# A change to a kernel

A Trainium2 kernel in Tile for eight cores. Each change is traced through the code before it is run; then its result is given, and at the end why.

## The inputs

From the reference program:

~~~python
D_MODEL = 1024
BATCH = 1
SEQ = 512
DEPTH = 2
GRID_W = 64
NA_WIN_ROWS = 8
NA_WIN_COLS = 16
NA_HEADS = 16
NA_HEAD_DIM = D_MODEL // NA_HEADS
MLA_HEADS = 16
MLA_Q_RANK = 384
MLA_KV_RANK = 256
MLA_NOPE = 64
MLA_ROPE = 32
MLA_V = 64
ROPE_BASE = 10000.0
Q_BLOCK = 128
PLE_DIM = 256
EPS = 1e-6
N_MIXERS = 2
N_A = (DEPTH + 1) // 2
N_B = DEPTH // 2
kernel_name = "hybrid_natten_mla_encoder"
_drawn_inputs = setup_float32
def setup_float32(seed: int = 0) -> dict:
    key = jax.random.key(0)
    ks = jax.random.split(key, 20)
    f32 = jnp.float32
    def w(k, shape, fan_in):
        return jax.random.normal(k, shape, f32) * fan_in ** -0.5
    def gain(k, shape):
        return 1.0 + 0.05 * jax.random.normal(k, shape, f32)
    na_in = 4 * NA_HEADS * NA_HEAD_DIM
    mla_in = MLA_Q_RANK + MLA_KV_RANK + MLA_ROPE + MLA_HEADS * MLA_V
    return {
        "x": jax.random.normal(ks[0], (BATCH, SEQ, D_MODEL), f32),
        "p": jax.random.normal(ks[1], (DEPTH, BATCH, SEQ, PLE_DIM), f32),
        "norm_g": gain(ks[2], (DEPTH, D_MODEL)),
        "na_w_in": w(ks[3], (N_A, D_MODEL, na_in), D_MODEL),
        "na_rpb": 0.1 * jax.random.normal(ks[4], (N_A, NA_HEADS, 2 * NA_WIN_ROWS - 1, 2 * NA_WIN_COLS - 1), f32),
        "na_w_out": w(ks[5], (N_A, NA_HEADS * NA_HEAD_DIM, D_MODEL), NA_HEADS * NA_HEAD_DIM),
        "mla_w_in": w(ks[6], (N_B, D_MODEL, mla_in), D_MODEL),
        "mla_q_norm": gain(ks[7], (N_B, MLA_Q_RANK)),
        "mla_w_qb": w(ks[8], (N_B, MLA_Q_RANK, MLA_HEADS * (MLA_NOPE + MLA_ROPE)), MLA_Q_RANK),
        "mla_kv_norm": gain(ks[9], (N_B, MLA_KV_RANK)),
        "mla_w_kvb": w(ks[10], (N_B, MLA_KV_RANK, MLA_HEADS * (MLA_NOPE + MLA_V)), MLA_KV_RANK),
        "mla_w_out": w(ks[11], (N_B, MLA_HEADS * MLA_V, D_MODEL), MLA_HEADS * MLA_V),
        "ple_norm": gain(ks[12], (DEPTH, D_MODEL)),
        "ple_w_gate": w(ks[13], (DEPTH, D_MODEL, D_MODEL), D_MODEL),
        "ple_w_proj": w(ks[14], (DEPTH, PLE_DIM, D_MODEL), PLE_DIM),
        "final_norm": gain(ks[15], (D_MODEL,)),
    }
def setup_float32(seed=0):
    import zlib
    import numpy as np
    out = dict(_drawn_inputs(seed))
    spreads = {}
    factors = {'norm_g': 6.554, 'na_rpb': 8.0, 'mla_q_norm': 8.0, 'mla_kv_norm': 8.0, 'ple_norm': 99.981}
    for name, (base, spread) in spreads.items():
        noise = np.random.default_rng([zlib.crc32(name.encode()), seed]).standard_normal(out[name].shape)
        drawn = base * np.exp(spread * noise) if base else spread * noise
        out[name] = __import__('jax').numpy.asarray(drawn.astype(out[name].dtype))
    for name, factor in factors.items():
        out[name] = (out[name] * factor).astype(out[name].dtype)
    return out
def setup_inputs():
    return {k: jnp.asarray(v).astype(jnp.bfloat16) for k, v in setup_float32(0).items()}
~~~

## The kernel

This version passes the check below.

~~~python
import numpy as np
from concourse import mybir
import concourse.bass as bass
BF = mybir.dt.bfloat16
F32 = mybir.dt.float32
F16 = mybir.dt.float16
F32R = mybir.dt.float32r
A = mybir.AluOpType
ACTF = mybir.ActivationFunctionType
AX = mybir.AxisListType
ET = mybir.EngineType
GROUPS = [list(range(8))]
EPS = 1e-6
SC = 96.0 ** -0.5
def input_shard_spec():
    c8 = ("core_a", "core_b", "hbm")
    return {
        "p": (None, None, c8, None),
        "na_rpb": (None, c8, None, None),
        "mla_w_qb": (None, None, c8),
        "mla_w_kvb": (None, None, c8),
    }
ALIAS = {
    "xall": "xT", "wo1": "wr", "wg1": "xw",
    "h1": "h0", "hp1": "hp", "th1": "gs", "t3": "t1", "x2": "hpg", "jk2": "t2",
    "sz1": "zs", "z1t": "zth", "ph1": "rB", "ob": "th", "hg1": "hg",
    "q1_0": "qz0", "q1_1": "qz1", "k1_0": "kTp", "k1_1": "zf", "v1": "vTp", "go": "gz",
    "oall": "wcl", "kraw0": "rBq", "kraw1": "dhi", "D": "BM", "pj1": "wk4",
}
def _tables():
    import ml_dtypes
    bf = ml_dtypes.bfloat16
    ident = np.eye(128, dtype=np.float32)
    rev = ident[::-1].copy()
    mask = np.zeros((128, 3, 32), np.float32)
    for ti, b in enumerate((0, 1, 3)):
        for pr in range(128):
            col = 16 * b + 15 - pr % 16
            st = min(max(col - 8, 0), 48)
            for cc in range(32):
                kc = 16 * b - 8 + cc
                if not (st <= kc < st + 16):
                    mask[pr, ti, cc] = -1e9
    pos = np.arange(512, dtype=np.float32)
    inv = (1.0 / (10000.0 ** (np.arange(0, 32, 2, dtype=np.float32) / 32))).astype(np.float32)
    ang = pos[:, None] * inv[None, :]
    c, s = np.cos(ang).T, np.sin(ang).T
    cs = np.concatenate([c, c, -s, s], 0)
    cs = (np.concatenate([cs, cs], 0) / 16).astype(np.float32)
    bfc = np.concatenate([ident, rev, mask.reshape(128, 96)], 1).astype(bf)
    c32 = np.concatenate([c, c], 0)
    s32 = np.concatenate([-s, s], 0)
    csk = np.stack([np.tile(c32, (4, 1)), np.tile(s32, (4, 1))], 1).astype(np.float32)
    return bfc, cs, csk
def kernel(tc, ins, outs):
    nc = tc.nc
    bfc_np, cs_np, csk_np = _tables()
    bfc_d = nc.inline_tensor(bfc_np, name="bfc")
    cs_d = nc.inline_tensor(cs_np, name="csd")
    csk_d = nc.inline_tensor(csk_np, name="cskd")
    out = outs[0]
    sync, act, dve, pool, pe = nc.sync, nc.scalar, nc.vector, nc.gpsimd, nc.tensor
    def after(inst, dep):
        tc.add_manual_dep(inst.ins, dep.ins.name,
                          mybir.DependencyInfo(mybir.DependencyClass.Sync, mybir.DependencyReason.DATA), reason="gate")
    with tc.sbuf_pool(name="sb", bufs=1) as P, tc.psum_pool(name="ps", bufs=1) as PS, \
            tc.manual_schedule(engines={ET.PE, ET.DVE, ET.Activation, ET.Pool, ET.SP}):
        def T(shape, dt, name, bufs=1):
            return P.tile(shape, dt, name=name, tag=ALIAS.get(name, name), bufs=bufs)
        def ptile(tag, bufs):
            return lambda shape, name, dt=F32: PS.tile(shape, dt, name=name, tag=tag, bufs=bufs)
        mmps, tpps, sps, smps = ptile("mm", 2), ptile("tp", 2), ptile("s", 2), ptile("sm", 2)
        wz = T([128, 512], BF, "warm")
        dve.memset(wz[:], 0.0)
        one1 = T([1, 1], F32, "one1")
        dve.memset(one1[:], 1.0)
        rpT = T([128, 2, 249], BF, "rpT")
        dve.memset(rpT[:], 0.0)
        epst = T([128, 1], F32, "epst")
        dve.memset(epst[:], EPS)
        dum = T([1, 1], F32, "dum")
        def table(func):
            act.activation(dum[:], one1[:], func)
        table(ACTF.Sqrt)
        def warm(n, ps=None, cols=512):
            if ps is None:
                ps = smps([128, 512], "fill")
            for _ in range(n):
                pe.matmul(ps[:, 0:cols], lhsT=wz[:, 0:128], rhs=wz[:, 0:cols], start=True, stop=True)
        x = ins["x"][0]
        bfc = T([128, 352], BF, "bfc")
        xw = T([128, 8192], BF, "xw")
        xt = [xw[:, 1024 * t:1024 * t + 1024] for t in range(4)]
        wb = [xw[:, 4096 + 1024 * j:5120 + 1024 * j].rearrange("p (k n) -> p k n", k=8) for j in range(4)]
        grow = T([37, 128], BF, "grow")
        sync.dma_start(out=xt[0], in_=x[0:128, :])
        sync.dma_start(out=bfc[:], in_=bfc_d[:, :])
        sync.dma_start(out=grow[0:16, :], in_=ins["norm_g"].rearrange("i (k p) -> (i k) p", p=128))
        for t in range(1, 4):
            sync.dma_start(out=xt[t], in_=x[128 * t:128 * t + 128, :])
        pid = sync.partition_id()
        w_in = ins["na_w_in"][0].rearrange("(k p) n -> p k n", p=128)
        rpb = ins["na_rpb"]
        def window(h, a, n, b, m, lo, hi):
            sync.dma_start(out=rpT[16 * a + b:16 * (a + n - 1) + b + m, h, lo:hi],
                           in_=bass.AP(rpb, 465 * h - 8 + 31 * a + b + lo, [[31, n], [1, m], [1, hi - lo]]))
        for j in range(4):
            for s in range(2):
                sync.dma_start(out=wb[j][:, 4 * s:4 * s + 4, :],
                               in_=w_in[:, 4 * s:4 * s + 4, bass.ds(pid * 128 + 1024 * j, 128)])
            if j == 1:
                window(0, 1, 7, 0, 16, 0, 249)
                window(1, 0, 7, 0, 16, 0, 249)
                window(0, 0, 1, 0, 8, 8, 249)
                window(0, 0, 1, 8, 8, 0, 249)
                window(1, 7, 1, 0, 8, 0, 249)
                window(1, 7, 1, 8, 8, 0, 241)
        xo = T([64, 1024], BF, "xo")
        sync.dma_start(out=xo[:], in_=x[bass.ds(pid * 64, 64), :])
        po = T([64, 2, 256], BF, "po")
        sync.dma_start(out=po[:], in_=ins["p"][:, 0].rearrange("i t c -> t i c"))
        sync.dma_start(out=grow[16:32, :], in_=ins["ple_norm"].rearrange("i (k p) -> (i k) p", p=128))
        sync.dma_start(out=grow[32:35, :], in_=ins["mla_q_norm"][0].rearrange("(k p) -> k p", p=128))
        sync.dma_start(out=grow[35:37, :], in_=ins["mla_kv_norm"][0].rearrange("(k p) -> k p", p=128))
        def loadw(src, kt, n, name, split, gate=None):
            t = T([128, kt, n], BF, name)
            v = src.rearrange("(k p) n -> p k n", p=128)
            st = kt // split
            for s in range(split):
                i = sync.dma_start(out=t[:, s * st:(s + 1) * st, :], in_=v[:, s * st:(s + 1) * st, :])
                if gate is not None and s == 0:
                    after(i, gate)
            return t
        w1v = ins["mla_w_in"][0].rearrange("(k p) n -> p k n", p=128)
        pj0 = loadw(ins["ple_w_proj"][0], 2, 1024, "pj0", 2)
        wkr = T([128, 8, 32], BF, "wkr")
        sync.dma_start(out=wkr[:], in_=w1v[:, :, 640:672])
        wo0 = loadw(ins["na_w_out"][0], 8, 1024, "wo0", 8)
        wg0 = T([128, 8, 1024], BF, "wg0")
        wg0v = ins["ple_w_gate"][0].rearrange("(k p) n -> p k n", p=128)
        NG = 5
        for s in range(NG):
            sync.dma_start(out=wg0[:, s, :], in_=wg0v[:, s, :])
        idb, rev = bfc[:, 0:128], bfc[:, 128:256]
        maskc = bfc[:, 256:352].rearrange("p (t c) -> p t c", t=3)
        warm(5)
        gps = smps([128, 16], "gps", BF)
        pe.transpose(gps[:], grow[0:16, :], idb[0:16, 0:16])
        gT0 = T([128, 16], F32, "gT0")
        dve.tensor_copy(gT0[:], gps[:])
        zf = T([128, 640], F32, "zf")
        qz = [T([128, 512], F32R, f"qz{h}") for h in range(2)]
        kTp = T([128, 8, 80], F32R, "kTp")
        vTp = T([128, 5, 8, 16], F16, "vTp")
        id16 = T([128, 128], F16, "id16")
        ones16 = T([128, 128], F16, "ones16")
        idf = T([128, 128], F32, "idf")
        onesf = T([128, 128], F32, "onesf")
        onesr = T([128, 128], F32R, "onesr")
        pool.memset(zf[:], 0.0)
        pool.memset(ones16[:], 1.0)
        pool.memset(onesf[:], 1.0)
        pool.tensor_copy(qz[0][64:128, :], zf[64:128, 0:512])
        pool.tensor_copy(qz[1][0:64, :], zf[0:64, 0:512])
        pool.tensor_copy(kTp[:].rearrange("p a b -> p (a b)"), zf[:])
        pool.memset(vTp[:], 0.0)
        pool.tensor_copy(onesr[:], onesf[:])
        pool.tensor_copy(id16[:], idb)
        pool.tensor_copy(idf[:], idb)
        ss = T([128, 4], F32, "ss")
        xT = T([128, 8, 512], F32R, "xT")
        wra = T([128, 4, 8, 128], F32R, "wr")
        wr = [wra[:, j] for j in range(4)]
        qp = mmps([128, 512], "qp")
        rhi = T([128, 4], F32R, "rhi")
        rlo = T([128, 4], F32R, "rlo")
        for t in range(4):
            jk = T([128, 1024], BF, "junk", bufs=2)
            act.activation(jk[:], xt[t], ACTF.Square, accum_out=ss[:, t:t + 1])
            tp = tpps([128, 8, 128], f"xtp{t}", BF)
            for k in range(8):
                pe.transpose(tp[:, k, :], xt[t][:, 128 * k:128 * k + 128], idb)
            if t in (1, 2):
                warm(2, qp)
            for lo, hi in (((0, 4), (4, 8)) if t == 0 else ((0, 8),)):
                dve.tensor_tensor(xT[:, lo:hi, 128 * t:128 * t + 128], tp[:, lo:hi],
                                  gT0[:, lo:hi].unsqueeze(2).broadcast_to([128, hi - lo, 128]), A.mult)
        rt = T([128, 4], F32, "rt")
        act.activation(rt[:], ss[:], ACTF.Sqrt, scale=1.0 / 1024, bias=epst[:])
        table(ACTF.Exp)
        rstd = T([128, 4], F32, "rstd")
        dve.reciprocal(rstd[:], rt[:])
        dve.tensor_copy(rhi[:], rstd[:])
        dve.tensor_tensor(rlo[:], rstd[:], rhi[:], A.subtract)
        dhi = T([128, 4, 128], F32R, "dhi")
        dlo = T([128, 4, 128], F32R, "dlo")
        for d, r in ((dhi, rhi), (dlo, rlo)):
            dve.tensor_tensor(d[:], idf[:].unsqueeze(1).broadcast_to([128, 4, 128]),
                              r[:].unsqueeze(2).broadcast_to([128, 4, 128]), A.mult)
        BM = T([128, 3, 2, 2, 8, 16], BF, "BM")
        def bias_mask(ty):
            for h in range(2):
                base = rpT[:, h, :]
                for hf in range(2):
                    tv = bass.AP(base.tensor, base.offset + 16 * hf, [list(base.ap[0]), [31, 8], [1, 16]])
                    pool.tensor_tensor(BM[:, ty, h, hf], tv,
                                       maskc[:, ty, 16 * hf:16 * hf + 16].unsqueeze(1).broadcast_to([128, 8, 16]), A.add)
        for j in (0, 1):
            for k4 in range(4):
                pool.tensor_copy(wr[j][:, 2 * k4:2 * k4 + 2, :], wb[j][:, 2 * k4:2 * k4 + 2, :])
        bias_mask(0)
        for k4 in range(4):
            pool.tensor_copy(wr[3][:, 2 * k4:2 * k4 + 2, :], wb[3][:, 2 * k4:2 * k4 + 2, :])
        bias_mask(1)
        bias_mask(2)
        def proj(ps, j, ks=range(8), lo=0, hi=512):
            for k in ks:
                pe.matmul(ps[:, lo:hi], lhsT=wr[j][:, k, :], rhs=xT[:, k, lo:hi], start=(k == 0), stop=(k == 7))
        proj(qp, 0, lo=0, hi=256)
        proj(qp, 0, lo=256, hi=512)
        kp = mmps([128, 512], "kp")
        proj(kp, 1, range(0, 3))
        rBp = smps([128, 512], "rBp")
        for e, d in enumerate((dhi, dlo)):
            pe.matmul(rBp[:], lhsT=onesr[:], rhs=d[:].rearrange("p t c -> p (t c)"), start=(e == 0), stop=(e == 1))
        rBq = T([128, 512], F32, "rBq")
        act.mul(rBq[:], rBp[:], 0.125)
        rB = T([128, 512], F32, "rB")
        act.copy(rB[:], rBp[:])
        for k2 in range(2):
            act.copy(wr[2][:, 4 * k2:4 * k2 + 4, :], wb[2][:, 4 * k2:4 * k2 + 4, :])
        r3d = rB[:].rearrange("p (r c) -> p r c", r=8)
        proj(kp, 1, range(3, 8))
        vp = mmps([128, 512], "vp")
        def qevac(h):
            sl = slice(64 * h, 64 * h + 64)
            dve.tensor_tensor(qz[h][sl].rearrange("p (b r c) -> p b r c", b=4, r=8),
                              qp[sl, :].rearrange("p (r b c) -> p b r c", r=8, b=4),
                              rBq[sl, :].rearrange("p (r b c) -> p b r c", r=8, b=4), A.mult)
        qevac(0)
        qevac(1)
        dve.tensor_tensor(kTp[:, :, 8:72], kp[:].rearrange("p (r c) -> p r c", r=8), r3d, A.mult)
        gps2 = smps([128, 37], "gps2", BF)
        pe.transpose(gps2[:], grow[:], idb[0:37, 0:37])
        gT = T([128, 37], F32, "gT")
        dve.tensor_copy(gT[:], gps2[:])
        xop = tpps([128, 8, 64], "xop", BF)
        for k in range(8):
            pe.transpose(xop[:, k, :], xo[:, 128 * k:128 * k + 128], idb[0:64, 0:64])
        xoT = T([128, 8, 64], F16, "xoT")
        act.copy(xoT[:], xop[:])
        ptp = tpps([128, 2, 2, 64], "ptp", BF)
        for i in range(2):
            for k in range(2):
                pe.transpose(ptp[:, i, k, :], po[:, i, 128 * k:128 * k + 128], idb[0:64, 0:64])
        pT = T([128, 2, 2, 64], BF, "pT")
        dve.tensor_copy(pT[:], ptp[:])
        CL = 0.125
        gTc = T([128, 5], F32, "gTc")
        dve.tensor_scalar(gTc[:], gT[:, 32:37], CL, None, A.mult)
        def gB_tile(c0, name):
            t = T([128, 8, 64], F16, name)
            pool.tensor_copy(t[:], gT[:, c0:c0 + 8].unsqueeze(2).broadcast_to([128, 8, 64]))
            return t
        pleB0 = gB_tile(16, "pleB0")
        g1B = gB_tile(8, "g1B")
        wk4 = T([128, 8, 2, 128], BF, "wk4")
        for (o, n, sc) in ((0, 32, 0), (128, 16, 16), (144, 16, 0)):
            wk4v = wk4[:].rearrange("p k m (e c) -> p k m e c", e=4)
            pool.tensor_copy(wk4v[:, :, o // 128, :, o % 128:o % 128 + n],
                             wkr[:, :, sc:sc + n].unsqueeze(2).broadcast_to([128, 8, 4, n]))
        pair = T([128, 64], F32, "pair")
        pool.tensor_tensor(pair[:], idf[:, 0:64], idf[:, 64:128], A.add)
        pleB1 = gB_tile(24, "pleB1")
        csx = T([128, 2, 512], F32, "csx")
        pool.memset(csx[0:64, 0, :], 1.0 / 16)
        pool.memset(csx[64:128, 1, :], 1.0 / 16)
        NP = ((0, 64), (64, 0))
        selz = T([128, 2, 128], F32, "selz")
        selb = T([128, 2, 128], F32R, "selb")
        pool.memset(selz[:], 0.0)
        for h in range(2):
            n0, p0 = NP[h]
            pool.memset(selz[0:64, h, n0:n0 + 64], 1.0)
            pool.memset(selz[64:128, h, p0:p0 + 64], 1.0)
        pool.tensor_copy(selb[:], selz[:])
        Ss, nms, Pms, dis = {}, {}, {}, {}
        def na_s(b):
            S = (sps if b < 2 else smps)([128, 2, 256], f"S{b}")
            for h in range(2):
                pe.matmul(S[:, h, :], lhsT=rev, rhs=BM[:, (0, 1, 1, 2)[b], h].rearrange("p a b c -> p (a b c)"), start=True, stop=False)
                pe.matmul(S[:, h, :], lhsT=qz[h][:, 128 * b:128 * b + 128],
                          rhs=kTp[:, :, 16 * b:16 * b + 32].rearrange("p r (f c) -> p f r c", f=2), start=False, stop=True)
            Ss[b] = S
        def na_soft(b):
            nm = T([128, 2], F32, "nm", bufs=2)
            dve.tensor_reduce(nm[:], Ss[b][:], AX.X, A.max, negate=True)
            Pm = T([128, 2, 256], F16, "Pm", bufs=2)
            rs = T([128, 2], F32, "rs", bufs=2)
            for h in range(2):
                act.activation(Pm[:, h, :], Ss[b][:, h, :], ACTF.Exp, bias=nm[:, h:h + 1], scale=1.0, accum_out=rs[:, h:h + 1])
            Pms[b], nms[b] = Pm, rs
        def na_norm(b):
            ri = T([128, 2], F32, "ri", bufs=2)
            dve.reciprocal(ri[:], nms[b][:])
            di = T([128, 2, 128], F16, "di", bufs=2)
            dve.tensor_tensor(di[:], id16[:].unsqueeze(1).broadcast_to([128, 2, 128]),
                              ri[:].unsqueeze(2).broadcast_to([128, 2, 128]), A.mult)
            dis[b] = di
        def na_tr(b):
            tp = tpps([128, 2, 2, 128], f"ptp{b}")
            for h in range(2):
                for hf in range(2):
                    pe.matmul(tp[:, h, hf, :], lhsT=Pms[b][:, h, 128 * hf:128 * hf + 128], rhs=dis[b][:, h, :], start=True, stop=True)
            return tp
        def na_pt(tp):
            PT = T([128, 2, 2, 128], F16, "PT", bufs=2)
            act.copy(PT[:], tp[:])
            return PT
        gz = T([128, 512], F16, "gz")
        def na_o(b, PT):
            OT = OTs[b] if b in OTs else (mmps if b < 2 else sps)([128, 128], f"OT{b}")
            for hf in range(2):
                for h in range(2):
                    pe.matmul(OT[64 * h:64 * h + 64, :], lhsT=vt[:, b + hf, 64 * h:64 * h + 64],
                              rhs=PT[:, h, hf, :], start=(hf == 0), stop=(hf == 1))
            return dve.scalar_tensor_tensor(gz[:].rearrange("p (r c) -> p r c", r=8)[:, :, 16 * b:16 * b + 16],
                                            OT[:].rearrange("p (r c) -> p r c", r=8), 0.5,
                                            sz[:].rearrange("p (r c) -> p r c", r=8)[:, :, 16 * b:16 * b + 16], A.mult, A.mult)
        o0 = T([128, 8, 64], F16, "o0")
        ccA = tc.collective(replica_groups=GROUPS, shared_outs=[o0[:]], sems=1)
        cA = ccA.__enter__()
        na_s(0)
        na_s(1)
        na_soft(0)
        na_soft(1)
        proj(vp, 2)
        na_s(2)
        na_norm(0)
        v3d = vp[:].rearrange("p (r c) -> p r c", r=8)
        dve.tensor_tensor(vTp[:, 1:4], v3d[:, :, 8:56].rearrange("p r (t c) -> p t r c", t=3),
                          r3d[:, :, 8:56].rearrange("p r (t c) -> p t r c", t=3), A.mult)
        dve.tensor_tensor(vTp[:, 0, :, 8:16], v3d[:, :, 0:8], r3d[:, :, 0:8], A.mult)
        dve.tensor_tensor(vTp[:, 4, :, 0:8], v3d[:, :, 56:64], r3d[:, :, 56:64], A.mult)
        tr0 = na_tr(0)
        PT0 = na_pt(tr0)
        na_soft(2)
        zp = mmps([128, 512], "zp")
        proj(zp, 3, range(0, 4))
        na_norm(1)
        vtp = tpps([128, 5, 128], "vtp", F16)
        for t in range(5):
            pe.transpose(vtp[:, t, :], vTp[:, t].rearrange("p r c -> p (r c)"), id16[:])
        vt = T([128, 5, 128], F16, "vt")
        dve.tensor_copy(vt[:], vtp[:])
        na_s(3)
        proj(zp, 3, range(4, 8))
        tr1 = na_tr(1)
        na_soft(3)
        PT1 = na_pt(tr1)
        na_norm(2)
        zs = T([128, 512], F32, "zs")
        dve.tensor_tensor(zs[:], zp[:], rB[:], A.mult)
        zth = T([128, 512], F32, "zth")
        act.activation(zth[:], zs[:], ACTF.Tanh, scale=0.5)
        PT2 = na_pt(na_tr(2))
        na_norm(3)
        sz = T([128, 512], F32, "sz")
        dve.scalar_tensor_tensor(sz[:], zth[:], 1.0, zs[:], A.add, A.mult)
        OTs = {}
        na_o(0, PT0)
        na_o(1, PT1)
        OTw = sps([128, 512], "OTw")
        warm(2, OTw)
        PT3 = na_pt(na_tr(3))
        na_o(2, PT2)
        g_last = na_o(3, PT3)
        pp0 = smps([128, 8, 64], "pp0")
        for n in range(8):
            for k in range(2):
                pe.matmul(pp0[:, n, :], lhsT=pj0[:, k, 128 * n:128 * n + 128], rhs=pT[:, 0, k, :], start=(k == 0), stop=(k == 1))
        table(ACTF.Sqrt)
        ph0 = T([128, 8, 64], F16, "ph0")
        act.mul(ph0[:], pp0[:], 0.5)
        inc = cA.remote_dma_broadcast_einops(o0[:], gz[:].rearrange("p (s f) -> p s f", s=8), remote_sem=cA.sems[0],
                                             rearrange="R p S f -> S p R f")
        cA.wait_inc(cA.sems[0], inc, acquire=[o0[:]])
        ccA.__exit__(None, None, None)
        for s in range(NG, 8):
            i = sync.dma_start(out=wg0[:, s, :], in_=wg0v[:, s, :])
            if s == NG:
                after(i, g_last)
        wcl = T([128, 8, 640], BF, "wcl")
        for s in range(4):
            sync.dma_start(out=wcl[:, 2 * s:2 * s + 2, :], in_=w1v[:, 2 * s:2 * s + 2, 0:640])
        csk = T([128, 2, 64], F32, "csk")
        sync.dma_start(out=csk[:], in_=csk_d[:, :, bass.ds(pid * 64, 64)])
        wqb = T([128, 3, 192], BF, "wqb")
        sync.dma_start(out=wqb[:], in_=ins["mla_w_qb"][0].rearrange("(k p) n -> p k n", p=128))
        wkvb = T([128, 2, 256], BF, "wkvb")
        sync.dma_start(out=wkvb[:], in_=ins["mla_w_kvb"][0].rearrange("(k p) n -> p k n", p=128))
        for h in range(2):
            sl = slice(64 - 64 * h, 128 - 64 * h)
            sync.dma_start(out=csx[sl, h, :], in_=cs_d[sl, :])
        wzh = T([128, 8, 128], BF, "wzh")
        for s in range(2):
            sync.dma_start(out=wzh[:, 4 * s:4 * s + 4, :], in_=w1v[:, 4 * s:4 * s + 4, bass.ds(pid * 128 + 672, 128)])
        ph0g = T([128, 8, 64], F16, "ph0g")
        pool.tensor_tensor(ph0g[:], ph0[:], g1B[:], A.mult)
        H2 = ((0, 4), (4, 8))
        def matT(w, act_t, name):
            res = []
            for a, (lo, hi) in enumerate(H2):
                ps = mmps([128, 4, 64], f"{name}{a}")
                for m in range(lo, hi):
                    for k in range(8):
                        pe.matmul(ps[:, m - lo, :], lhsT=w[:, k, 128 * m:128 * m + 128], rhs=act_t[:, k, :],
                                  start=(k == 0), stop=(k == 7))
                res.append(ps)
            return res
        yps = matT(wo0, o0, "yp")
        h0 = T([128, 8, 64], F32, "h0")
        hg = T([128, 8, 64], F16, "hg")
        sq = T([128, 8, 64], F16, "sq", bufs=2)
        for a, (lo, hi) in enumerate(H2):
            dve.tensor_tensor(h0[:, lo:hi], yps[a][:], xoT[:, lo:hi], A.add)
            dve.tensor_tensor(hg[:, lo:hi], h0[:, lo:hi], pleB0[:, lo:hi], A.mult)
            act.activation(sq[:, lo:hi], h0[:, lo:hi], ACTF.Square, scale=1.0 / 32)
        hp = T([128, 8, 64], F32, "hp")
        pool.tensor_tensor(hp[:], h0[:], ph0[:], A.add)
        hpg = T([128, 8, 64], F16, "hpg")
        pool.tensor_tensor(hpg[:], hp[:], g1B[:], A.mult)
        gps_ = [mmps([128, 4, 64], f"gp{a}") for a in range(2)]
        def gate0(a, ks):
            for m in range(4 * a, 4 * a + 4):
                for k in ks:
                    pe.matmul(gps_[a][:, m - 4 * a, :], lhsT=wg0[:, k, 128 * m:128 * m + 128], rhs=hg[:, k, :],
                              start=(k == 0 and m == 4 * a), stop=(k == 7), skip_group_check=True)
        gate0(0, range(0, 4))
        gate0(1, range(0, 4))
        s0 = smps([128, 64], "s0")
        for m in range(8):
            pe.matmul(s0[:], lhsT=ones16[:], rhs=sq[:, m, :], start=(m == 0), stop=(m == 7))
        gate0(0, range(4, 8))
        gate0(1, range(4, 8))
        rt0 = T([128, 64], F32, "rt0")
        act.activation(rt0[:], s0[:], ACTF.Sqrt, bias=epst[:])
        table(ACTF.Exp)
        r0 = T([128, 64], F32, "r0")
        dve.reciprocal(r0[:], rt0[:])
        gs = T([128, 8, 64], F32, "gs")
        th = T([128, 8, 64], F16, "th")
        t1 = T([128, 8, 64], F16, "t1")
        x1g = T([128, 8, 64], F16, "x1g")
        for a, (lo, hi) in enumerate(H2):
            dve.tensor_tensor(gs[:, lo:hi], gps_[a][:], r0[:].unsqueeze(1).broadcast_to([128, 4, 64]), A.mult)
            act.activation(th[:, lo:hi], gs[:, lo:hi], ACTF.Tanh, scale=0.5)
        table(ACTF.Sqrt)
        for a, (lo, hi) in enumerate(H2):
            dve.tensor_tensor(t1[:, lo:hi], th[:, lo:hi], ph0g[:, lo:hi], A.mult)
            dve.tensor_tensor(x1g[:, lo:hi], t1[:, lo:hi], hpg[:, lo:hi], A.add)
        t2 = T([128, 8, 64], F32, "t2")
        dve.tensor_tensor(t2[:], th[:], ph0[:], A.mult)
        x1 = T([128, 8, 64], F32, "x1")
        dve.tensor_tensor(x1[:], t2[:], hp[:], A.add)
        cpq = mmps([128, 3, 64], "cpq")
        cpk = mmps([128, 2, 64], "cpk")
        kr = smps([128, 2, 64], "kr")
        warm(7, cpq[:].rearrange("p m t -> p (m t)"), 192)
        def latent(ks, start):
            for ps, w, n in ((kr, [wk4[:, :, m, :] for m in range(2)], 2),
                             (cpk, [wcl[:, :, 128 * m:128 * m + 128] for m in (3, 4)], 2),
                             (cpq, [wcl[:, :, 128 * m:128 * m + 128] for m in range(3)], 3)):
                for m in range(n):
                    for k in ks:
                        pe.matmul(ps[:, m, :], lhsT=w[m][:, k, :], rhs=x1g[:, k, :], start=(k == 0 and m == 0), stop=(k == 7),
                                  skip_group_check=True)
        latent(range(0, 4), True)
        latent(range(4, 8), False)
        csend = T([128, 6, 64], F16, "csend")
        csq = T([128, 5, 64], F16, "csq")
        sq1 = T([128, 8, 64], F16, "sq", bufs=2)
        act.activation(sq1[:], x1[:], ACTF.Square, scale=1.0 / 32)
        krt = T([128, 2, 64], F32, "krt")
        dve.tensor_tensor(krt[:], kr[:], csk[:], A.mult)
        dve.tensor_tensor(csend[:, 3:5, :], cpk[:], gTc[:, 3:5].unsqueeze(2).broadcast_to([128, 2, 64]), A.mult)
        act.activation(csq[:, 3:5, :], cpk[:], ACTF.Square, scale=1.0 / 16)
        dve.tensor_tensor(csend[:, 5, :], krt[:, 0, :], krt[:, 1, :], A.add)
        c_last = dve.tensor_tensor(csend[:, 0:3, :], cpq[:], gTc[:, 0:3].unsqueeze(2).broadcast_to([128, 3, 64]), A.mult)
        act.activation(csq[:, 0:3, :], cpq[:], ACTF.Square, scale=1.0 / 16)
        call = T([128, 8, 6, 64], F16, "call")
        rall = T([128, 8, 4], F32, "rall")
        xall = T([128, 8, 8, 64], F16, "xall")
        ccB = tc.collective(replica_groups=GROUPS, shared_outs=[call[:], rall[:], xall[:]], sems=3)
        cB = ccB.__enter__()
        inc = cB.remote_dma_broadcast_einops(call[:].rearrange("p r m t -> p r (m t)"), csend[:].rearrange("p m t -> p (m t)"),
                                             remote_sem=cB.sems[0], repeat="R p f -> S p R f")
        inc0 = inc
        wq1 = T([128, 3, 2, 128], BF, "wq1")
        wkn = T([128, 2, 2, 64], BF, "wkn")
        wqv = wqb[:].rearrange("p k (h c) -> p k h c", h=2)
        wkv = wkvb[:].rearrange("p k (h c) -> p k h c", h=2)
        for h in range(2):
            n0, p0 = NP[h]
            for (d, c, n) in ((n0, 0, 64), (p0, 64, 32), (p0 + 32, 80, 16), (p0 + 48, 64, 16)):
                pool.tensor_copy(wq1[:, :, h, d:d + n], wqv[:, :, h, c:c + n])
        pool.tensor_copy(wkn[:], wkv[:, :, :, 0:64])
        st = smps([128, 3], "st")
        for c, (src, lo, n) in enumerate(((sq1, 0, 8), (csq, 0, 3), (csq, 3, 2))):
            for m in range(n):
                for e in range(2):
                    pe.matmul(st[64 * e:64 * e + 64, c:c + 1], lhsT=src[:, lo + m, :], rhs=ones16[:, 0:1],
                              start=(m == 0), stop=(m == n - 1))
        kps = mmps([128, 512], "k1p")
        warm(5, kps)
        vv = T([128, 3], F32, "vv")
        ep = T([128, 1], F32, "ep")
        dve.tensor_scalar(vv[:, 0:1], st[:, 0:1], EPS, None, A.add)
        dve.tensor_scalar(ep[:], st[:, 0:1], EPS, EPS * EPS, A.mult, A.add)
        dve.tensor_scalar(vv[:, 1:2], st[:, 1:2], 256.0 / 384, ep[:], A.mult, A.add)
        dve.tensor_scalar(vv[:, 2:3], st[:, 2:3], ep[:], None, A.add)
        sv = T([128, 3], F32, "sv")
        act.activation(sv[:], vv[:], ACTF.Sqrt)
        table(ACTF.Exp)
        rr = T([128, 3], F32, "rr")
        dve.reciprocal(rr[:], sv[:])
        QS = 1.0 / 16
        rsend = T([128, 4], F32, "rsend")
        dve.tensor_scalar(rsend[:, 0:1], rr[:, 1:2], SC / (CL * QS), None, A.mult)
        dve.tensor_scalar(rsend[:, 1:2], rr[:, 1:2], -SC / (CL * QS), None, A.mult)
        dve.tensor_scalar(rsend[:, 3:4], rr[:, 2:3], 1.0 / CL, None, A.mult)
        dve.tensor_scalar(rsend[0:64, 2:3], rr[0:64, 2:3], 1.0 / CL, None, A.mult)
        r_last = dve.tensor_copy(rsend[64:128, 2:3], rr[64:128, 0:1])
        inc = cB.remote_dma_broadcast_einops(rall[:], rsend[:], remote_sem=cB.sems[1], repeat="R p f -> S p R f")
        cB.wait_inc(cB.sems[0], inc0, acquire=[call[:]])
        cB.wait_inc(cB.sems[1], inc, acquire=[rall[:]])
        dz = T([64, 64], F32, "dz")
        dve.tensor_scalar(dz[:], idf[0:64, 0:64], rr[0:64, 0:1], None, A.mult)
        rzp = smps([128, 64], "rzp")
        pe.matmul(rzp[:], lhsT=onesf[0:64, :], rhs=dz[:], start=True, stop=True)
        r1B = T([128, 64], F32, "r1B")
        act.copy(r1B[:], rzp[:])
        W1 = {}
        def wts1():
            W1["pj1"] = loadw(ins["ple_w_proj"][1], 2, 1024, "pj1", 2, gate=xn_last)
            W1["wo1"] = loadw(ins["mla_w_out"][0], 8, 1024, "wo1", 8)
            W1["wg1"] = loadw(ins["ple_w_gate"][1], 8, 1024, "wg1", 8)
            fgB = W1["fgB"] = T([128, 512], BF, "fgB")
            for hf in range(2):
                sync.dma_start(out=fgB[64 * hf:64 * hf + 64, :],
                               in_=bass.AP(ins["final_norm"], 512 * hf, [[0, 64], [1, 512]]))
        kraw = [T([128, 512], F32, f"kraw{h}") for h in range(2)]
        q1 = [T([128, 512], F16, f"q1_{h}") for h in range(2)]
        k1 = [T([128, 512], F16, f"k1_{h}") for h in range(2)]
        for k in range(2):
            pe.matmul(kps[:], lhsT=wkn[:, k].rearrange("p h d -> p (h d)"), rhs=call[:, :, 3 + k, :], start=(k == 0), stop=(k == 1))
        for h in range(2):
            n0, p0 = NP[h]
            act.copy(kraw[h][n0:n0 + 64, :], kps[n0:n0 + 64, :])
            pool.tensor_copy(kraw[h][p0:p0 + 64, :].rearrange("p (r t) -> p r t", r=8), call[p0:p0 + 64, :, 5, :])
        D = T([128, 8, 64], F32R, "D")
        dve.tensor_tensor(D[:], pair[:].unsqueeze(1).broadcast_to([128, 8, 64]), rall[:, :, 2:3].broadcast_to([128, 8, 64]), A.mult)
        x1n = T([128, 8, 64], F16, "x1n")
        xn_last = dve.tensor_tensor(x1n[:], x1g[:], r1B[:].unsqueeze(1).broadcast_to([128, 8, 64]), A.mult)
        inc2 = cB.remote_dma_broadcast_einops(xall[:].rearrange("p r k t -> p r (k t)"), x1n[:].rearrange("p k t -> p (k t)"),
                                              remote_sem=cB.sems[2], repeat="R p f -> S p R f")
        cB.wait_inc(cB.sems[2], inc2, acquire=[xall[:]])
        ccB.__exit__(None, None, None)
        wts1()
        rk = [tpps([128, 512], f"rk{h}") for h in range(2)]
        for h in range(2):
            ps = sps([128, 512], f"q1p{h}")
            for k in range(3):
                pe.matmul(ps[:], lhsT=wq1[:, k, h, :], rhs=call[:, :, k, :], start=(k == 0), stop=(k == 2))
            pe.matmul(rk[h][:], lhsT=selb[:, h, :], rhs=D[:].rearrange("p r t -> p (r t)"), start=True, stop=True)
            dve.tensor_tensor(q1[h][:], ps[:], csx[:, h, :], A.mult)
            dve.tensor_tensor(k1[h][:], kraw[h][:], rk[h][:], A.mult)
        v1 = T([128, 4, 128], F16, "v1")
        vsc = T([128, 4, 1], F32, "vsc")
        for e in range(2):
            pool.tensor_copy(vsc[64 * e:64 * e + 64], rall[64 * e:64 * e + 64, e::2, 3:4])
        def v_mm():
            v1p = smps([128, 4, 128], "v1p")
            for t in range(4):
                for k in range(2):
                    for e in range(2):
                        pe.matmul(v1p[64 * e:64 * e + 64, t, :].rearrange("p (h d) -> p h d", h=2), lhsT=call[:, 2 * t + e, 3 + k, :],
                                  rhs=wkv[:, k, :, 64:128], start=(k == 0), stop=(k == 1))
            for t in range(4):
                act.mul(v1[:, t, :], v1p[:, t, :], vsc[:, t, :])
        v_mm()
        st1 = {}
        def ml_s(R):
            S = (sps if R % 2 else smps)([128, 512], f"T{R}")
            for h in range(2):
                pe.matmul(S[64 * h:64 * h + 64, :], lhsT=q1[h][:, 64 * R:64 * R + 64], rhs=k1[h][:], start=True, stop=True)
            st1[R] = [S]
        def ml_soft(R, norm=None):
            S = st1[R][0]
            mx = T([128, 1], F32, "mx1", bufs=3)
            dve.tensor_reduce(mx[:], S[:], AX.X, A.max)
            if norm is not None:
                ml_recip(norm)
            nb = T([128, 1], F32, "nb1", bufs=3)
            dve.tensor_scalar(nb[:], mx[:], rall[:, R, 1:2], None, A.mult)
            Pm = T([128, 512], F16, "Pm1", bufs=3)
            rs = T([128, 1], F32, "rs1", bufs=3)
            act.activation(Pm[:], S[:], ACTF.Exp, bias=nb[:], scale=rall[:, R, 0:1], accum_out=rs[:])
            st1[R] += [Pm, rs]
        def ml_recip(R):
            ri = T([128, 1], F32, "ri1", bufs=3)
            dve.reciprocal(ri[:], st1[R][2][:])
            di = T([128, 128], F16, "di1", bufs=3)
            (pool if R < 7 else dve).tensor_scalar(di[:], id16[:], ri[:], None, A.mult)
            st1[R].append(di)
        def ml_tr(R):
            _, Pm, _, di = st1[R]
            tp = tpps([128, 4, 128], f"qtp{R}")
            for kk in range(4):
                pe.matmul(tp[:, kk, :], lhsT=Pm[:, 128 * kk:128 * kk + 128], rhs=di[:], start=True, stop=True)
            st1[R].append(tp)
        def ml_pt(R):
            tp = st1[R][4]
            PT = T([128, 4, 128], F16, "PT1", bufs=3)
            if R in (1, 4):
                dve.tensor_copy(PT[:], tp[:])
            else:
                act.copy(PT[:], tp[:])
            st1[R].append(PT)
        def ml_o(R):
            PT = st1[R][5]
            for kk in range(4):
                for h in range(2):
                    pe.matmul(O1[R // 4][64 * h:64 * h + 64, 64 * (R % 4):64 * (R % 4) + 64], lhsT=v1[:, kk, 64 * h:64 * h + 64],
                              rhs=PT[:, kk, 64 * h:64 * h + 64], start=(kk == 0), stop=(kk == 3))
        O1 = None
        go = T([128, 512], F16, "go")
        o1r = T([128, 8, 64], F16, "o1r")
        ccC = tc.collective(replica_groups=GROUPS, shared_outs=[o1r[:]], sems=1)
        cC = ccC.__enter__()
        ml_s(0)
        ml_s(1)
        ml_soft(0)
        ml_soft(1)
        z1ps = mmps([128, 512], "z1p")
        O1 = [mmps([128, 256], "O1a")]
        z1t = T([128, 512], F32, "z1t")
        sz1 = T([128, 512], F32, "sz1")
        def z1_mm(ks):
            for k in ks:
                pe.matmul(z1ps[:], lhsT=wzh[:, k, :], rhs=xall[:, :, k, :], start=(k == 0), stop=(k == 7))
        ml_s(2)
        for R in range(8):
            if R == 6:
                O1.append(mmps([128, 256], "O1b"))
            if R + 3 < 8:
                ml_s(R + 3)
            if R == 0:
                ml_recip(0)
            ml_tr(R)
            if R >= 2:
                ml_o(R - 2)
            if R < 4:
                z1_mm((2 * R, 2 * R + 1))
            if R + 2 < 8:
                ml_soft(R + 2, R + 1)
            elif R + 1 < 8:
                ml_recip(R + 1)
            if R >= 1:
                ml_pt(R - 1)
            if R == 4:
                act.activation(z1t[:], z1ps[:], ACTF.Tanh, scale=0.5)
            if R == 5:
                dve.scalar_tensor_tensor(sz1[:], z1t[:], 1.0, z1ps[:], A.add, A.mult)
            if R == 6:
                dve.scalar_tensor_tensor(go[:, 0:256], O1[0][:], 0.5, sz1[:, 0:256], A.mult, A.mult)
        ml_pt(7)
        pq = sps([128, 512], "pq")
        ml_o(6)
        warm(1, pq)
        ml_o(7)
        dve.scalar_tensor_tensor(go[:, 256:512], O1[1][:], 0.5, sz1[:, 256:512], A.mult, A.mult)
        table(ACTF.Sqrt)
        inc = cC.remote_dma_broadcast_einops(o1r[:], go[:].rearrange("p (s f) -> p s f", s=8), remote_sem=cC.sems[0],
                                             rearrange="R p S f -> S p R f")
        cC.wait_inc(cC.sems[0], inc, acquire=[o1r[:]])
        ccC.__exit__(None, None, None)
        oallt = T([128, 2, 8, 256], BF, "oall")
        oall = [oallt[:, e] for e in range(2)]
        ccD = tc.collective(replica_groups=GROUPS, shared_outs=[oallt[:]], sems=2)
        cD = ccD.__enter__()
        for k in range(2):
            for hf in range(2):
                pe.matmul(pq[64 * hf:64 * hf + 64, :], lhsT=pT[:, 1, k, :], rhs=W1["pj1"][:, k, 512 * hf:512 * hf + 512],
                          start=(k == 0), stop=(k == 1))
        ph1 = T([128, 512], F16, "ph1")
        act.mul(ph1[:], pq[:], 0.5)
        yps = matT(W1["wo1"], o1r, "yq")
        h1 = T([128, 8, 64], F32, "h1")
        hg1 = T([128, 8, 64], F16, "hg1")
        h16 = T([128, 8, 64], F16, "h16")
        sq2 = T([128, 8, 64], F16, "sq", bufs=2)
        for a, (lo, hi) in enumerate(H2):
            dve.tensor_tensor(h1[:, lo:hi], yps[a][:], x1[:, lo:hi], A.add)
            dve.tensor_tensor(hg1[:, lo:hi], h1[:, lo:hi], pleB1[:, lo:hi], A.mult)
            act.activation(sq2[:, lo:hi], h1[:, lo:hi], ACTF.Square, scale=1.0 / 32)
            pool.tensor_copy(h16[:, lo:hi], h1[:, lo:hi])
        g1 = [mmps([128, 256], f"g1p{e}") for e in range(2)]
        def gate1(e, ks):
            for k in ks:
                for hf in range(2):
                    pe.matmul(g1[e][64 * hf:64 * hf + 64, :], lhsT=hg1[:, k, :],
                              rhs=W1["wg1"][:, k, 512 * hf + 256 * e:512 * hf + 256 * e + 256], start=(k == 0), stop=(k == 7))
        gate1(0, range(0, 4))
        gate1(1, range(0, 4))
        s1 = smps([128, 1], "s1")
        for k in range(8):
            for hf in range(2):
                pe.matmul(s1[64 * hf:64 * hf + 64, :], lhsT=sq2[:, k, :], rhs=ones16[:, 0:1], start=(k == 0), stop=(k == 7))
        hq = sps([128, 512], "hq")
        for k in range(4):
            for hf in range(2):
                pe.matmul(hq[64 * hf:64 * hf + 64, 128 * k:128 * k + 128], lhsT=h16[:, 4 * hf + k, :], rhs=id16[:],
                          start=True, stop=True)
        gate1(0, range(4, 8))
        gate1(1, range(4, 8))
        rt2 = T([128, 1], F32, "rt2")
        act.activation(rt2[:], s1[:], ACTF.Sqrt, bias=epst[:])
        table(ACTF.Exp)
        r2 = T([128, 1], F32, "r2")
        r2h = T([128, 1], F32, "r2h")
        dve.reciprocal(r2[:], rt2[:])
        dve.tensor_scalar(r2h[:], r2[:], 0.5, None, A.mult)
        hp1 = T([128, 512], F16, "hp1")
        dve.tensor_tensor(hp1[:], hq[:], ph1[:], A.add)
        th1 = T([128, 512], F16, "th1")
        t3 = T([128, 512], F16, "t3")
        x2 = T([128, 512], F16, "x2")
        jk2 = T([128, 512], F32, "jk2")
        sf = T([128, 1], F32, "sf")
        sfp = smps([128, 1], "sfp")
        for e in range(2):
            sl = slice(256 * e, 256 * e + 256)
            act.activation(th1[:, sl], g1[e][:], ACTF.Tanh, scale=r2h[:])
        table(ACTF.Sqrt)
        for e in range(2):
            sl = slice(256 * e, 256 * e + 256)
            dve.tensor_tensor(t3[:, sl], th1[:, sl], ph1[:, sl], A.mult)
            dve.tensor_tensor(x2[:, sl], t3[:, sl], hp1[:, sl], A.add)
        dve.scalar_tensor_tensor(jk2[:], x2[:], 1.0, x2[:], A.mult, A.mult, accum_out=sf[:])
        for hf in range(2):
            pe.matmul(sfp[64 * hf:64 * hf + 64, :], lhsT=pair[:], rhs=sf[:], start=True, stop=True)
        x2g = T([128, 512], F16, "x2g")
        dve.tensor_tensor(x2g[:], x2[:], W1["fgB"][:], A.mult)
        rt3 = T([128, 1], F32, "rt3")
        act.activation(rt3[:], sfp[:], ACTF.Sqrt, scale=1.0 / 1024, bias=epst[:])
        r3 = T([128, 1], F32, "r3")
        dve.reciprocal(r3[:], rt3[:])
        ob = T([128, 512], BF, "ob")
        ov = out[0].rearrange("(r t) (h n) -> h t r n", r=8, h=2)
        for e in range(2):
            sl = slice(256 * e, 256 * e + 256)
            dve.tensor_scalar(ob[:, sl], x2g[:, sl], r3[:], None, A.mult)
            inc = cD.remote_dma_broadcast_einops(oall[e], ob[:, sl], remote_sem=cD.sems[e], repeat="R p f -> S p R f")
            cD.wait_inc(cD.sems[e], inc, acquire=[oall[e]])
        ccD.__exit__(None, None, None)
        for e in range(2):
            sl = slice(256 * e, 256 * e + 256)
            sync.dma_start(out=ov[0][:, :, sl], in_=oall[e][0:64])
            act.dma_start(out=ov[1][:, :, sl], in_=oall[e][64:128])
~~~

## The check

Each version is built for the chip and then run in the instruction-level simulator with its race detector on. The run must end, and the outputs must be finite and agree with the reference within bounds. A version can fail by a data race, a semaphore race, a deadlock, NaN or inf, wrong values, a read of memory that it has not written, or a refusal by the build. The simulator fills memory that was never written with NaN and refuses most reads of bytes that still belong to an earlier tile. Tile gives a tile its slot at its first write; tiles of one tag take their slots in the order in which the code first writes them, while other ready work may be reordered; a deadlock over slots is found when the kernel is built.

## Change 1, to the kernel above

~~~diff
--- before.py
+++ after.py
@@ -1,4 +1,5 @@
 import numpy as np
+from concourse.replica_groups import get_cc_xor_peer_info
 from concourse import mybir
 import concourse.bass as bass
 BF = mybir.dt.bfloat16
@@ -761,8 +762,17 @@
         for e in range(2):
             sl = slice(256 * e, 256 * e + 256)
             dve.tensor_scalar(ob[:, sl], x2g[:, sl], r3[:], None, A.mult)
-            inc = cD.remote_dma_broadcast_einops(oall[e], ob[:, sl], remote_sem=cD.sems[e], repeat="R p f -> S p R f")
-            cD.wait_inc(cD.sems[e], inc, acquire=[oall[e]])
+        for arm in tc.SwitchCoreId([mybir.EngineType.Pool], n=512):
+            r = arm.logical % 8
+            peer = get_cc_xor_peer_info(arm.logical, r, node_id_4=arm.node_id_4)
+            for e in range(2):
+                cD.remote_dma(oallt[:, e, r], ob[:, 256 * e:256 * e + 256], remote_sem=cD.sems[e],
+                              pid=peer.peer_pid, routing_id=peer.peer_routing_id, dma_engine_mask=peer.peer_dma_mask)
+            if r == 0:
+                for e in range(2):
+                    got = sum(bin(get_cc_xor_peer_info(arm.logical + k, k, node_id_4=arm.node_id_4).peer_dma_mask).count("1")
+                              for k in range(8))
+                    cD.wait_inc(cD.sems[e], got, acquire=[oall[e]])
         ccD.__exit__(None, None, None)
         for e in range(2):
             sl = slice(256 * e, 256 * e + 256)
~~~

### Trace

**Step 1. The hunks.**
- Hunk 1 imports `get_cc_xor_peer_info`. It touches no buffer.
- Hunk 2 keeps the two `dve.tensor_scalar(ob[:, sl], ...)` writes. It removes from the loop both `cD.remote_dma_broadcast_einops(oall[e], ..., repeat="R p f -> S p R f")` and the `cD.wait_inc` after each.
- It adds a switch over the core id on the Pool engine with 512 arms. Each arm issues two `cD.remote_dma` calls into `oallt[:, e, r]`, on `cD.sems[0]` and `cD.sems[1]`. Only arms with `r == 0` get `wait_inc`, with a computed count.
- The lines after `ccD.__exit__` are unaltered: four DMAs from `oall[e]` to `out`. The pool tags touched are `wcl` (name `oall`) and `th` (name `ob`). No PSUM is touched.

**Step 2. The import and names.** `get_cc_xor_peer_info` is imported before its use. `oallt` is `T([128, 2, 8, 256], BF, "oall")`, allocated before `ccD` opens, and `oallt[:]` is its shared output. `arm`, `r`, `peer`, `e` and `got` are all assigned before use. The fields `peer_pid`, `peer_routing_id` and `peer_dma_mask`, and the body of the helper, are not printed. Its name says that the peer is the logical id XOR the second argument.

**Step 3. Shapes.** The source `ob[:, 256*e:256*e+256]` is `[128, 256]` bf16, 512 bytes per partition. The destination `oallt[:, e, r]` is `[128, 256]` bf16. For `e=0, r=0` it covers elements 0 to 255 of the row. For `e=0, r=3` it covers 768 to 1023, and for `e=1, r=7` it covers 3840 to 4095, the end of the 8192-byte row. The slices are disjoint and in bounds. Source and destination are both SBUF with equal dtype, so no cast is involved.

**Step 4. Is `ob` complete before it is sent?** Both DVE writes precede the switch in the code, and the sends read `ob`. The write and the read are visible accesses of one tile, so a dependency from DVE to the sending block can be derived. Losing the overlap of half 0's send with half 1's multiply costs only time.

**Step 5. Where do the sends of the eight cores go?**
- Core 0: `r = 0`, peer 0 XOR 0 = 0, destination slot 0 on core 0.
- Core 1: `r = 1`, peer 1 XOR 1 = 0, slot 1 on core 0.
- Core 4: `r = 4`, peer 4 XOR 4 = 0, slot 4 on core 0.
- Core 7: `r = 7`, peer 7 XOR 7 = 0, slot 7 on core 0.

For a logical id such as 13, `r = 5` and 13 XOR 5 = 8, the first core of that group. Every send in a group of eight therefore lands on one core. The removed line had `R p f -> S p R f`: every receiver got the blocks of all senders. That property is gone; cores 1 to 7 receive nothing.

**Step 6. Does core 0's wait have the right count?** On arm 0, `got` sums the popcount of the masks for calls `(0 + k, k)`, k = 0 to 7. These are the very calls that senders 0 to 7 make, with `arm.logical + k` as the sender and `k` as its `r`. If each engine in a mask posts one increment, the sum equals what arrives. The Trainium skill's page on DMA says that each participating engine's last descriptor is a strongly ordered +1 that lands after that engine's data, and that only the full count means that all data has landed. Waiting for the total of all eight senders is a full count. The two halves have separate semaphores, so half 1 cannot fill in for half 0. Whether `remote_dma` adds one per engine is in unprinted code; under that reading core 0 neither hangs nor reads early.

**Step 7. Does a core without a wait hang?** Cores 1 to 7 have no `wait_inc` in their arm, and nobody increments their `cD.sems`. Nothing waits for an increment that fails to come. The removed block took its two waits with it, and on these cores nothing replaces them. What `ccD.__exit__` itself checks or waits for is not printed.

**Step 8. Who writes `oall` on cores 1 to 7 before the output DMAs?** The lines after the switch run on every core, since they stand outside any arm and have no condition:

`sync.dma_start(out=ov[0][:, :, sl], in_=oall[e][0:64])`
`act.dma_start(out=ov[1][:, :, sl], in_=oall[e][64:128])`

On core 1 with `e=0`, sync reads partitions 0 to 63, 8 × 256 bf16, all of slots 0 to 7. Candidate writers of those bytes:
- The local send of core 1 writes core 0's slot 1, not core 1's.
- Core 0's send has peer 0, so nothing from core 0 reaches core 1.
- Cores 2 to 7 have peer 0 as well.
- No memset or copy of `oallt` exists anywhere in the printed kernel.

The tile is unwritten on core 1, and likewise on cores 2 to 7, for both `e`.

**Step 9. What do those bytes hold?** `ALIAS` maps `"oall": "wcl"`, with `bufs=1`. The earlier occupant is `wcl = T([128, 8, 640], BF, "wcl")`, 10240 bytes per partition, loaded from `mla_w_in` by four DMAs and last read in `latent`. The 8192 bytes of `oallt` lie within that slot. On cores 1 to 7 they still hold `wcl`'s weights. These are finite numbers, so without ownership tracking `out` there would be filled with latent projection weights. The stated simulator refuses most reads of bytes that still belong to an earlier tile, so the output DMA should be stopped at its read, before any comparison.

**Step 10. Could the build's view hide this?** The `acquire=[oall[e]]` in the arms with `r == 0` may make the builder regard `oallt` as written, since the trace passes through all arms. That could satisfy allocation when building. It does not put data on core 1, where that arm does not run. If acquisition marked ownership for every core, the read would instead deliver the weights and the comparison would fail, unless only core 0's `out` is compared. No printed line limits the check or the output to core 0, and the preceding code had every core write the whole of `out`.

**Step 11. Remaining places.** On core 0 the sync and act output DMAs follow the Pool wait, which names `oall[0]` and `oall[1]` in `acquire`, so the landed data is ordered before the reads. Remote writes into core 0's `wcl` slot need that core to be finished with `wcl`; `latent` ran long before, and `oallt[:]` is declared in `shared_outs`, though the ready protocol is not printed. Whether the builder accepts a wait present in only some arms, or 512 arms under `manual_schedule`, cannot be read from the printed lines; a refusal remains possible.

**Step 12. Weighing.** The finding of steps 8 and 9 holds on every schedule: seven of eight cores store a tile that nothing has written on them, over bytes last owned by `wcl`. The expected first failure is the refused read at the output DMA. Wrong values rank next, if the read is let through. A builder refusal over the one-sided wait comes after that. A pass would require that the other cores' reads and outputs be ignored altogether.

Verdict before the run: it reads memory that it has not written, or goes out of bounds (chance of passing: 12 in 100).

### Result

The version read memory that it had not written, or went out of bounds.

~~~text
concourse.bass_interp.WorkerFailure: Worker process crashed during simulation: 2 (exit code 1), 3 (exit code 1), 4 (exit code 1), 6 (exit code 1)
Worker 2 raised RuntimeError: Attempt to read data for sbuf tensor oall_1241 (id: 199) accessed memory that's potentially conflicting with
- wcl_553 (line 70, id: 90)
(The other workers' errors are in this exception's `raised`, and on stderr.)
~~~

## Why change 1 failed

Another version passed the same check. Against the failing version:

~~~diff
--- before.py
+++ after.py
@@ -762,7 +762,7 @@
         for e in range(2):
             sl = slice(256 * e, 256 * e + 256)
             dve.tensor_scalar(ob[:, sl], x2g[:, sl], r3[:], None, A.mult)
-        for arm in tc.SwitchCoreId([mybir.EngineType.Pool], n=512):
+        for arm in tc.SwitchCoreId([mybir.EngineType.Pool, mybir.EngineType.SP, mybir.EngineType.Activation], n=512):
             r = arm.logical % 8
             peer = get_cc_xor_peer_info(arm.logical, r, node_id_4=arm.node_id_4)
             for e in range(2):
@@ -773,8 +773,8 @@
                     got = sum(bin(get_cc_xor_peer_info(arm.logical + k, k, node_id_4=arm.node_id_4).peer_dma_mask).count("1")
                               for k in range(8))
                     cD.wait_inc(cD.sems[e], got, acquire=[oall[e]])
+                for e in range(2):
+                    sl = slice(256 * e, 256 * e + 256)
+                    sync.dma_start(out=ov[0][:, :, sl], in_=oall[e][0:64])
+                    act.dma_start(out=ov[1][:, :, sl], in_=oall[e][64:128])
         ccD.__exit__(None, None, None)
-        for e in range(2):
-            sl = slice(256 * e, 256 * e + 256)
-            sync.dma_start(out=ov[0][:, :, sl], in_=oall[e][0:64])
-            act.dma_start(out=ov[1][:, :, sl], in_=oall[e][64:128])
~~~

The change sends every block to one core: with `r = arm.logical % 8` and `get_cc_xor_peer_info(arm.logical, r, ...)`, sender `r` of a group reaches the core whose logical id is id XOR `r`, the group's first. The removed `repeat="R p f -> S p R f"` had filled `oall` on every core.

The output DMAs stayed outside any arm, so all eight cores still ran `sync.dma_start(out=ov[0][:, :, sl], in_=oall[e][0:64])` and its `act` twin. On cores other than the first nothing had written `oallt`. Its slot comes from `"oall": "wcl"`, and the bytes still belonged to `wcl`, as the message says for worker 2: `oall_1241` against `wcl_553`.

The rule is the simulator's: most reads of bytes still owned by an earlier tile are refused, those of the output DMAs here included.

In the repair, hunk 2 moves the output DMAs under `if r == 0`, after the waits, and removes the outside copies. Hunk 1 adds SP and Activation to the switch, the engines that issue those DMAs. Only the core that receives all eight blocks then reads `oall`; that cures the read on the others.

On a chip (not run) the other cores would store bytes nobody sent them, so their `out` would be wrong; this follows from the code.

The trace in hindsight. The forecast was right. Step 8 decided it, with step 5: all sends go to the first core, while the output DMAs stand outside the arms. Step 9 foretold the owner named in the message, `wcl`. Step 6 speaks of "Waiting for the total", but by the settled rule `wait_inc` only declares the count, and later accesses of `oall[e]` wait for it; its engine-by-engine increment rested on unprinted code. Step 11 is false in "follow the Pool wait": by default `wait_inc` executes nothing on Pool, and the output DMAs themselves wait for the count. Step 7 is false in "nobody increments their `cD.sems`" and "nothing replaces them": by the settled rule an access after the join waits for the largest count over the arms, on every core, and the join pads the semaphores of the arms without a wait up to it, so the other cores neither hang nor skip the wait; the padding brings no data. The result settles two doubts: the build accepted the one-sided wait and 512 arms, and `acquire` in one arm did not hide the read in step 10.

To carry over. When a broadcast to all cores becomes a send to one core, check that every later read of the receive buffer is confined to the core that receives.
